# A change to a kernel

A Trainium2 kernel in raw Bass. Each change is traced through the code before it is run; then its result is given, and at the end why.

## The inputs

From the reference program:

~~~python
D_MODEL = 1024
BATCH = 1
SEQ = 256
DEPTH = 2
N_A_LAYERS = DEPTH // 2
N_B_LAYERS = DEPTH - N_A_LAYERS
PLE_DIM = 256
SSM_DIM = D_MODEL
SSM_GROUP_DIM = 16
SSM_GROUPS = SSM_DIM // SSM_GROUP_DIM
SSM_STATE = 64
SSM_CHUNK = 128
N_HEADS = 8
HEAD_DIM = 64
Q_BLOCK = 128
REL_BUCKETS = 32
REL_MAX_EXACT = REL_BUCKETS // 2
REL_MAX_DIST = 128
D_FF = 2816
CONV_WIDTH = 3
NEG_INF = -1e30
EPS = 1e-6
A_HEADS = 8
A_KV_HEADS = 2
A_WIDTH = A_HEADS * HEAD_DIM
A_KV_WIDTH = A_KV_HEADS * HEAD_DIM
IDX_HEADS = 4
IDX_DIM = 64
IDX_SCALE = (IDX_HEADS * IDX_DIM) ** -0.5
TOPK_MAX = 256
POOL_WINDOWS = (2, 4, 8, 16)
POOL_GROUP = 128
POOL_WIDTH = POOL_GROUP * len(POOL_WINDOWS)
EVEN_MIX_WIDTH = A_WIDTH + POOL_WIDTH
EVEN_IN_COLS = A_WIDTH + 2 * A_KV_WIDTH + IDX_HEADS * IDX_DIM + IDX_DIM + IDX_HEADS + POOL_WIDTH
C_HEADS = 16
C_WIDTH = C_HEADS * HEAD_DIM
D_FF_2 = -(-8 * D_MODEL // (3 * 256)) * 256
N_EVEN = (DEPTH + 1) // 2
N_ODD = DEPTH // 2
def setup_inputs(seed=0):
    out = dict(first_inputs(seed))
    for name, value in second_inputs(seed + 1).items():
        if name != "x":
            out[name + "_2"] = value
    return out
def setup_inputs(seed=0):
    import zlib
    import numpy as np
    out = dict(_drawn_inputs(seed))
    spreads = {}
    factors = {'ssm_norm': 3.835,
     'ssm_lambda_re': 8.0,
     'lambda_q1': 3.418,
     'lambda_k1': 4.62,
     'lambda_q2': 2.94,
     'lambda_k2': 4.326,
     'ple_norm': 3.691,
     'ev_q_norm_g_2': 8.0,
     'ev_k_norm_g_2': 8.0}
    for name, (base, spread) in spreads.items():
        noise = np.random.default_rng([zlib.crc32(name.encode()), seed]).standard_normal(out[name].shape)
        drawn = base * np.exp(spread * noise) if base else spread * noise
        out[name] = __import__('jax').numpy.asarray(drawn.astype(out[name].dtype))
    for name, factor in factors.items():
        out[name] = (out[name] * factor).astype(out[name].dtype)
    return out
~~~

## The kernel

This version passes the check below. Parts that the changes do not touch are left out, as marked.

~~~python
import math
from contextlib import ExitStack
import numpy as np
import concourse.bass as bass
from concourse import mybir
P = 128
D = 1024
T = 256
KT = D // P
TT = T // P
FF = 2816
STEPS = FF // (2 * P)
GROUPS, GDIM, STATE = 64, 16, 64
PAIRS = GROUPS // 2
HEADS, HD = 8, 64
# ... lines 16 to 20 left out
ROUND = 1.5 * 2.0 ** 23
LAM_INIT = 0.8 - 0.6 * math.exp(-0.3)
TWO_PI = 6.2831850
RING = 6
SPLIT = 3
QUARTERS = 4
# ... lines 27 to 29 left out
START, BANK, N_SLOTS, _u = {}, {}, 0, 0
for _name, _n in STAGES:
    START[_name], BANK[_name] = N_SLOTS, _u
    N_SLOTS += _n
    _u += {"ffn": 2 * STEPS, "ple": 4}.get(_name[:3], _n)
# ... lines 35 to 41 stand in the diff
COLS, _c = {}, 0
for _name, _n in [("gain", len(GAINS) * KT), ("conv", 2 * 22 * 8), ("dskip", KT), ("qk", 2),
                  ("subln", 1), ("evqk", 2), ("lam", 4), ("pscale", 4), ("ones", P),
                  ("ident", P)]:
# ... lines 46 to 49 left out
class Count:
    def __init__(self, sem):
        self.sem, self.n, self.i, self.per = sem, 0, None, 0
    def value(self):
        return self.n if self.i is None else self.i * self.per + self.n
# ... lines 55 to 59 left out
class Counts:
    def __init__(self, eng, sems):
        self.eng, self.sems, self.c = eng, sems, {}
    def of(self, name):
        if name not in self.c:
            self.c[name] = Count(self.sems(name))
        return self.c[name]
    def up(self, ins, name):
        c = self.of(name)
        c.n += 1
        ins.then_inc(c.sem, 1)
    def up_and_wait(self, ins, name):
        self.up(ins, name)
        self.eng.wait_ge(self.of(name).sem, self.of(name).value())
    def tell(self, name):
        c = self.of(name)
        c.n += 1
        self.eng.sem_inc(c.sem, 1)
    def wait(self, name, k=1):
        c = self.of(name)
        c.n += k
        self.eng.wait_ge(c.sem, c.value())
# ... lines 82 to 88 left out
def program(nc, a, out):
    f32, f32r = mybir.dt.float32, mybir.dt.float32r
    ALU, ACT, AX = mybir.AluOpType, mybir.ActivationFunctionType, mybir.AxisListType
    ctx = ExitStack()
    with ctx:
# ... lines 94 to 99 stand in the diff
        sq = sb("sq", [P, KT, T])
        par = sb("par", [P, N_COLS])
        rstd = sb("rstd", [P, T])
        tok = sb("tok", [P, 4])
        little = sb("little", [P, 8])
# ... lines 105 to 115 stand in the diff
        aux = [side[:, i] for i in range(2)]
        eps, neg_lam, sub_g, lam_e = little[:, 0:1], little[:, 1:2], little[:, 2:3], little[:, 3:5]
        def pcol(name, lo=0, n=None):
            s, e = COLS[name]
            return par[:, s + lo:(s + lo + n) if n else e]
        ident, ones = pcol("ident"), pcol("ones")
# ... lines 122 to 124 left out
        def sem(name):
            if name not in sems:
                sems[name] = ctx.enter_context(nc.semaphore(name))
            return sems[name]
        ring_full = [sem(f"ring_full{i}") for i in range(RING)]
        DMAS = ["par", "x", "s5_par", "s5_mat", "s5_c", "s5_t", "pe0", "pe1", "bias_oh", "bias_w",
                "bias_r", "halves", "causal", "stickmask", "outd"]
        dma = {n: sem(f"dma_{n}") for n in DMAS}
        def carve(*sizes):
            at, views = 0, []
            for shape in sizes:
                n = int(np.prod(shape))
                v = mix[:, at:at + n]
                if len(shape) == 2:
                    v = v.rearrange("p (a b) -> p a b", a=shape[0])
                if len(shape) == 3:
                    v = v.rearrange("p (a b c) -> p a b c", a=shape[0], b=shape[1])
                views.append(v)
# ... lines 143 to 158 stand in the diff
            (KT, T), (KT, T), (TT, D), (HEADS, T), (3, 2 * T), (2, 2 * T), (2, 2 * T), (2, T),
            (2, 2 * T), (64,), (P,))
        at = KT * T * 2 + TT * D + HEADS * T + 12 * T + 8 * T + 64 + P
        d_sq_r = mix_r[:, at:at + 4 * T].rearrange("p (a b) -> p a b", a=2)
# ... lines 163 to 171 left out
        at = 256 + 256 + 4 * T + 3 * T + 5 * 2 * T
        e_sq_r = mix_r[:, at:at + 4 * T].rearrange("p (a b) -> p a b", a=2)
        at += 2 * 2 * T
        e_half_r = mix_r[:, at:at + P]
# ... lines 176 to 188 stand in the diff
            return opnd[SET[name]][:, 1]
        block = ctx.enter_context(nc.Block())
        @block.sync
        def _(sp):
            def load(r, slot):
# ... lines 194 to 201 stand in the diff
                    sp.wait_ge(sem("w_ready"), i * RING + (r + 1))
                    load(r, bass.ds(i * RING + (RING + r), 1))
            for s in range(RING * (turns + 1), N_SLOTS):
                sp.wait_ge(sem("w_ready"), s - RING + 1)
                load(s % RING, slice(s, s + 1))
            c = Counts(sp, sem)
            for m in range(KT):
                c.wait("x_ready", 8 * 9 + 1 if m == 0 else 1)
                sp.dma_start(out[m], x[:, m]).then_inc(dma["outd"], 16)
            sp.wait_ge(dma["outd"], 16 * KT)
        @block.gpsimd
        def _(pool):
            c = Counts(pool, sem)
            def low_part(s, k=0):
                c.wait("w_hi_ready")
                r, b = (s + k) % RING, (s + k) % SPLIT
                for q in range(QUARTERS):
                    cols = slice(q * 2048 // QUARTERS, (q + 1) * 2048 // QUARTERS)
# ... lines 220 to 265 stand in the diff
                    c.enter(i, w_hi_ready=RING, w_ready=RING)
                    for k in range(RING):
                        low_part(first, k)
# ... lines 269 to 273 left out
            src, dst = e_u, e_pb
            for g in range(4):
                wdt = 2 ** g
                c.up_and_wait(nc.gpsimd.tensor_tensor(dst[:, g:, 16:], src[:, g:, 16:], src[:, g:, 16 - wdt:16 + T - wdt],
                                                      ALU.add), "pool_step")
                src, dst = dst, e_pa if g % 2 == 0 else e_pb
# ... lines 280 to 283 left out
            pool.wait_ge(sem("pool_step"), c.of("pool_step").value())
# ... lines 285 to 287 left out
        def _(act):
# ... lines 289 to 295 left out
                    act.wait_ge(sem("mm_done"), dyn * RING + (s - SPLIT + 1))
                c.up(A(w_hi[:, s % SPLIT], ring[:, s % RING], ACT.Copy), "w_hi_ready")
            def high_parts_to(s):
                while ahead[0] <= min(s, N_SLOTS - 1):
                    high_part(ahead[0])
                    ahead[0] += 1
# ... lines 302 to 306 left out
            def from_psum(name, m, src, buf, scale=1.0):
                b = buf[:, m % 2]
                if m >= 2:
                    act.wait_ge(sem("lo_ready"), KT * UNIT[name] + m - 1)
                c.up_and_wait(A(b, src, ACT.Copy, scale=scale), "act_step")
                c.up(A(hi(name)[:, m], b, ACT.Copy), "hi_ready")
            def rms(tokens=False):
                nc.scalar.preload_act_table_set("natural_log_exp_and_others")
                c.wait("ssq")
                c.up_and_wait(A(rstd[:], aux[1][:, 0:T], ACT.Ln, scale=1.0 / D, bias=eps), "act_step")
                c.up(A(rstd[:], rstd[:], ACT.Exp, scale=-0.5), "rstd")
                if tokens:
# ... lines 319 to 379 stand in the diff
                c.up(A(hi(name)[:, m], x[:, m], ACT.Copy, scale=gain(name, m)), "hi_ready")
            for m in range(KT):
                s = START["glu"] + m
                high_parts_to(s + 2)
                act.wait_ge(sem("mm_done"), s + 1)
# ... lines 385 to 387 left out
                operand_tile("ffn0", m)
            def ffn(l, end):
# ... lines 390 to 395 left out
                def slot(k, i=None):
# ... lines 397 to 400 left out
                    j, part = (0, k) if k < 2 else ((k + 1) // 3, (k - 2) % 3)
# ... lines 402 to 465 left out
            def attn_copy(n, at, per):
                nk = n % 2 + 1
                c.wait("at_ps")
                src = up[n % 2][:].rearrange("p a t -> p (a t)").rearrange("p (j k q) -> p j k q", j=per, k=4 // per)
                for j in range(per):
                    t = (n // 2) % 2
                    dst = at[:, per * t + j].rearrange("p (k q) -> p k q", k=2)[:, 0:nk, (n % 2) * P:(n % 2) * P + P]
# ... lines 473 to 582 left out
        def _(dve):
            c = Counts(dve, sem)
            V = nc.vector
            def step(ins):
                c.up_and_wait(ins, "dve_step")
            def low_tile(name, m, squares=True):
                c.wait("hi_ready")
# ... lines 590 to 593 left out
            def low_of(name, m, buf):
                c.wait("hi_ready")
                c.up(V.tensor_tensor(lo(name)[:, m], buf[:, m % 2], hi(name)[:, m].bitcast(f32), ALU.subtract),
                     "lo_ready")
            def add_square(m):
                c.wait("sq_ready")
                if m > 1:
                    dve.wait_ge(sem("sq_sum"), c.of("sq_sum").value())
                if m:
                    c.up(V.tensor_tensor(sq[:, 0], sq[:, 0], sq[:, m], ALU.add), "sq_sum")
            def over_rms(dst, u):
# ... lines 605 to 761 stand in the diff
                step(V.tensor_tensor(f_h[:, 0], up[m % 2][:, 0], f_gg[:, 0], ALU.mult))
                c.tell("up_free")
                c.up_and_wait(V.tensor_tensor(x[:, m], x[:, m], f_h[:, 0], ALU.add), "x_ready")
                if m:
                    low_tile("ffn0", m - 1)
            low_tile("ffn0", KT - 1)
            def ffn(l, end):
# ... lines 769 to 773 left out
                c.wait("rstd")
                def tile(s, k, u, i, n, parity, part):
                    dve.wait_ge(sem("mm_done"), s + k + 1 if i is None else i * 6 + (s + k + 1))
                    if conv:
                        over_rms(f_u[:, 0:2, 2:258], u)
                        for t, o in ((0, gate_ps), (1, val_ps)):
# ... lines 780 to 788 left out
                            ins = V.scalar_tensor_tensor(o, f_u[:, t, 0:256], w4[0], o, ALU.mult, ALU.add)
# ... lines 790 to 833 left out
                    dve.wait_ge(sem("mm_done"), S + g + 2)
# ... lines 835 to 851 left out
                    dve.wait_ge(sem("mm_done"), S + g + 1)
# ... lines 853 to 860 left out
                dve.wait_ge(sem("mm_done"), s + 1)
# ... lines 862 to 864 left out
                dve.wait_ge(sem("mm_done"), s + 1)
# ... lines 866 to 909 left out
            def diff_normed(n):
                c.wait("hn_rstd")
                dst = (d_k if n % 2 == 0 else d_q)[:, 2 * (n // 2):2 * (n // 2) + 2]
# ... lines 913 to 942 left out
                    c.up(V.scalar_tensor_tensor(lo("diff")[:, h], sq[:, h], sub_g, hi("diff")[:, h].bitcast(f32),
                                                ALU.mult, ALU.subtract), "lo_ready")
# ... lines 945 to 951 left out
            dve.wait_ge(sem("mm_done"), S + 1)
# ... lines 953 to 969 left out
                dve.wait_ge(sem("mm_done"), S + 6 + g)
# ... lines 971 to 998 left out
            dve.wait_ge(sem("mm_done"), S + 3)
# ... lines 1000 to 1026 left out
            for n in range(8):
                dve.wait_ge(sem("mm_done"), S + 5 + n)
                dst = (k_k if n % 2 == 0 else k_q)[:, 2 * (n // 2):2 * (n // 2) + 2]
# ... lines 1030 to 1060 left out
        def _(pe):
            c = Counts(pe, sem)
            MM = nc.tensor.matmul
            used = [0]
            def slot_ready(s, i=None):
                pe.wait_ge(sem("w_ready"), s + 1 if i is None else i * 6 + (s + 1))
            def bank(i=None, loop_uses=0):
                u = used[0]
                used[0] += 1
                if u >= 2:
                    pe.wait_ge(sem("up_free"), u - 1 if i is None else i * 4 + (u - 1))
                return up[u % 2]
            def three(o, l_hi, l_lo, r_hi, r_lo, start, stop):
                MM(o, l_hi, r_hi, start=start, stop=False, skip_group_check=True)
                MM(o, l_lo, r_hi, start=False, stop=False, skip_group_check=True)
                return MM(o, l_hi, r_lo, start=False, stop=stop, skip_group_check=True)
# ... lines 1077 to 1131 left out
            def rms(tokens=False, adds=KT - 1):
                c.wait("sq_sum", adds)
                ins = MM(aux[1][:, 0:T], ones, sq[:, 0], start=True, stop=True)
                if tokens:
                    for t in range(TT):
                        ins = MM(aux[0][:, t:t + 1], sq[:, 0, t * P:(t + 1) * P], ones[:, 0:1], start=True, stop=True)
                c.up(ins, "ssq")
            pe.wait_ge(dma["par"], 16)
            c.wait("lam_prod")
# ... lines 1141 to 1193 stand in the diff
                up_slot("s5", S + m)
            def ffn(l, name):
# ... lines 1196 to 1344 left out
            pe.wait_ge(sem("up_free"), BANK["evout"])
# ... lines 1346 to 1368 left out
                        pe.wait_ge(sem("hi_ready"), KT * UNIT["mixed"] + h - 1)
# ... lines 1370 to 1424 left out
                        pe.wait_ge(sem("hi_ready"), KT * UNIT["stick"] + m - 1)
# ... lines 1426 to 1454 left out
    glu = i["ssm_w_glu"][0]
# ... lines 1456 to 1464 left out
    kv, wq = i["kv_w"], i["attn_w_q"][0]
# ... lines 1466 to 1507 left out
    lam = np.zeros((P, 4), f)
# ... lines 1509 to 1553 left out
~~~

## The check

Each version is built for the chip and then run in the instruction-level simulator with its race detector on. The run must end, and the outputs must be finite and agree with the reference within bounds. A version can fail by a data race, a semaphore race, a deadlock, NaN or inf, wrong values, a read of memory that it has not written, or a refusal by the build. The simulator fills memory that was never written with NaN and refuses most reads of bytes that still belong to an earlier tile.

## Change 1, to the kernel above

~~~diff
--- before.py
+++ after.py
@@ -35,7 +35,7 @@
 UNITS = ["ssm", "s5", "ffn0", "ple0", "kv", "q", "diff", "ffn1", "ple1", "even", "mixed", "ffn2",
          "odd", "stick", "ffn3"]
 UNIT = {n: i for i, n in enumerate(UNITS)}
-SET = dict(ssm=2, s5=1, ffn0=0, ple0=0, kv=1, q=0, diff=1, ffn1=0, ple1=0, even=1, mixed=1,
+SET = dict(ssm=1, s5=1, ffn0=0, ple0=0, kv=1, q=0, diff=1, ffn1=0, ple1=0, even=1, mixed=1,
            ffn2=0, odd=0, stick=1, ffn3=0)
 GAINS = ["ssm", "ffn0", "ple0", "kv", "q", "ffn1", "ple1", "even", "ffn2", "odd", "ffn3"]
 GAIN = {n: i for i, n in enumerate(GAINS)}
@@ -94,6 +94,8 @@
         def sb(name, shape, dt=f32):
             return ctx.enter_context(nc.sbuf_tensor(name, shape, dt))
         ring = sb("ring", [P, RING, 2048])
+        with nc.sbuf_tensor("s5_work", [P, 2, SPLIT, 2048], f32) as s5_work:
+            pass
         w_hi = sb("w_hi", [P, SPLIT, 2048], f32r)
         w_lo = sb("w_lo", [P, SPLIT, 2048], f32r)
         x = sb("x", [P, KT, T])
@@ -105,11 +107,9 @@
         with nc.sbuf_tensor("mix_r", [P, MIX], f32r) as mix_r:
             pass
         mix = sb("mix", [P, MIX])
-        with nc.sbuf_tensor("opnd_first", [P, 2, KT, T], f32r) as opnd_first:
+        with nc.sbuf_tensor("s5_cm", [P, 2, 2, PAIRS, 32], f32) as s5_cm:
             pass
-        with nc.sbuf_tensor("s5_area", [P, 2, 2 * KT, T], f32) as s5_area:
-            pass
-        opnd = [sb(f"opnd{i}", [P, 2, KT, T], f32r) for i in range(2)] + [opnd_first]
+        opnd = [sb(f"opnd{i}", [P, 2, KT, T], f32r) for i in range(2)]
         acc = ctx.enter_context(nc.psum_tensor("acc", [P, 4, 512], f32))
         up = [ctx.enter_context(nc.psum_tensor(f"up{i}", [P, 2, T], f32)) for i in range(2)]
         side = ctx.enter_context(nc.psum_tensor("side", [P, 2, 512], f32))
@@ -143,16 +143,22 @@
                 at += n
             assert at <= MIX, at
             return views
-        (s_cs, s_sn, s_p, s_c, s_b, s_y, s_tmat, s_prep, s_mag, s_phi, s_e, s_t, s_init) = carve(
-            (PAIRS, P), (PAIRS, P), (2, 2, 2 * T), (2, PAIRS, 32), (2, KT, P), (2, T), (P,), (3, PAIRS), (PAIRS,),
-            (PAIRS,), (3, PAIRS), (2, 2, 2), (2, 2))
-        s_p = s_p.rearrange("p a e (k t) -> p a e k t", k=2)
-        s_work = s_y.rearrange("p a (b c) -> p (a b) c", c=PAIRS)
-        s_m = s5_area[:, 0].rearrange("p k t -> p (k t)").rearrange(
-            "p (m e k t) -> p m e k t", m=4, e=2, k=2)
-        s_raw = s5_area[:, 1].rearrange("p (a h k) t -> p a h (k t)", a=2, h=2)[:, :, 1].rearrange(
-            "p a (b c) -> p a b c", b=PAIRS)
-        s_cf = s_p[:, 0].rearrange("p e k t -> p (e k t)").rearrange("p (b c) -> p b c", b=PAIRS)
+        (s_cs, s_sn, s_in, s_k0, s_y, s_tmat, s_prep, s_small, s_r) = carve(
+            (PAIRS, P), (PAIRS, P), (2, 2, KT * P), (KT, P), (2, T), (P,), (3, PAIRS), (20, PAIRS), (4, P))
+        def batches(v):
+            return v.rearrange("p (n k a t) -> p n k a t", n=2, k=2, t=P)
+        s_z, s_m = batches(s5_work[:, 0, 2]), batches(s5_work[:, 1, 2])
+        s_pc, s_ps = batches(s5_work[:, 0, 0]), batches(s5_work[:, 1, 0])
+        def flat(v):
+            return v.rearrange("p a b -> p (a b)")
+        def halves(v):
+            return v.rearrange("p (k a b) -> p k a b", k=2, b=32)
+        s_craw, s_t0, s_t1 = halves(flat(s_cs)[:, 0:2048]), halves(flat(s_cs)[:, 2048:4096]), halves(flat(s_sn)[:, 0:2048])
+        s_bt, s_ab = halves(ring[:, 5]), halves(ring[:, 0])
+        def batch_order(v):
+            return v.rearrange("p (m q i) -> p m i q", m=4, i=2)
+        def pair_order(v):
+            return v.rearrange("p (m i q) -> p m i q", m=4, i=2)
         (f_u, f_c, f_gg, f_h, f_pe) = carve((4, 258), (4, T), (2, T), (2, T), (4, T))
         gate_ps, val_ps, h_ps = side[:, 0, 0:T], side[:, 1, 0:T], side[:, 1, T:2 * T]
         (d_k, d_q, d_v, d_bias, d_tmp, d_sq, d_l, d_a, d_at, d_st, d_half) = carve(
@@ -176,13 +182,8 @@
         e_pb = e_tmp.rearrange("p a b -> p (a b)")[:, 0:4 * (16 + T)].rearrange("p (a b) -> p a b", a=4)
         (k_k, k_q, k_v, k_mask, k_tri, k_z, k_t, k_b, k_a, k_out) = carve(
             (KT, T), (KT, T), (TT, D), (384,), (P,), (6, 384), (2, 384), (2, 384), (2, 384), (2, T))
-        b_hi, b_lo = (v[:, START["w_in"] + 2].rearrange("p (r m c) -> p r m c", r=2, m=KT) for v in (w_hi, w_lo))
-        def by_chunk(v):
-            return v.rearrange("p e k (c t) -> p e (k c) t", c=2)
-        def chunks(v):
-            return v.rearrange("p e (c t) -> p e c t", c=2)
-        def local(table, n, k):
-            return table[:, 2 * n:2 * n + 2].unsqueeze(2).broadcast_to([P, 2, k, P])
+        def by_parity(v):
+            return v.rearrange("p (j s) -> p s j", s=2)
         def hi(name):
             return opnd[SET[name]][:, 0]
         def lo(name):
@@ -194,8 +195,10 @@
                 sp.dma_start(ring[:, r], a["stream"][slot].rearrange("a p n -> (a p) n")).then_inc(ring_full[r], 16)
             sp.dma_start(par[:], a["par"]).then_inc(dma["par"], 16)
             sp.dma_start(x[:], a["x"]).then_inc(dma["x"], 16)
-            for s in range(RING):
+            for s in range(RING - 1):
                 load(s, slice(s, s + 1))
+            sp.wait_ge(sem("k0_ps"), 1)
+            load(RING - 1, slice(RING - 1, RING))
             turns = N_SLOTS // RING - 1
             with sp.Fori(0, turns) as i:
                 for r in range(RING):
@@ -220,46 +223,19 @@
                     ins = nc.gpsimd.tensor_tensor(w_lo[:, b, cols], ring[:, r, cols], w_hi[:, b, cols].bitcast(f32),
                                                   ALU.subtract)
                 c.up(ins, "w_ready")
-            c.wait("w_hi_ready")
-            c.wait("w_ready")
-            for s in range(1, START["glu"]):
-                low_part(s)
-            pool.wait_ge(dma["s5_c"], 16)
-            c.wait("s5_f")
-            w = s_work
-            cr, ci = s_raw[:, 0], s_raw[:, 1]
-            fr = w[:, 9].unsqueeze(2).broadcast_to([P, PAIRS, 32])
-            fi = w[:, 10].unsqueeze(2).broadcast_to([P, PAIRS, 32])
-            for k, (f0, f1, op) in enumerate([(fr, fi, ALU.subtract), (fi, fr, ALU.add)]):
-                c.up(nc.gpsimd.tensor_tensor(s_c[:, k], cr, f0, ALU.mult), "pool_step")
-                c.up_and_wait(nc.gpsimd.tensor_tensor(s_cf, ci, f1, ALU.mult), "pool_step")
-                c.up_and_wait(nc.gpsimd.tensor_tensor(s_c[:, k], s_c[:, k], s_cf, op), "s5_c_ready")
-            def sums(n):
-                m, r = s_m[:, n % 3], s_m[:, 3]
+            c.up(nc.gpsimd.memset(s_k0, 0.0), "s5_zero")
+            c.up(nc.gpsimd.memset(s_r[:, :, 0:1], 0.0), "s5_zero")
+            for n in range(KT):
+                z, m = s_z[:, n % 2], s_m[:, n % 2]
                 c.wait("s5_prod", 2)
-                c.up(nc.gpsimd.tensor_tensor(m[:, :, 1], r[:, :, 0], m[:, :, 1], ALU.subtract), "s5_sum")
-                c.up(nc.gpsimd.tensor_tensor(m[:, :, 0], m[:, :, 0], r[:, :, 1], ALU.add), "s5_sum")
-            def products(n):
-                z = s_m[:, n % 3]
-                c.wait("s5_scan")
                 if n:
-                    c.wait("s5_y_cos")
-                c.up(nc.gpsimd.tensor_tensor(by_chunk(s_p[:, 0]), local(s_cs, n, 4), by_chunk(z), ALU.mult),
-                     "s5_out_pool")
-                if n:
-                    c.wait("s5_y")
-                c.up(nc.gpsimd.tensor_tensor(chunks(s_p[:, 1, :, 1]), local(s_sn, n, 2), chunks(z[:, :, 1]), ALU.mult),
-                     "s5_out_pool")
-            c.wait("s5_tables", 4)
-            for n in range(2 * KT + 1):
-                if n < 2 * KT:
-                    sums(n)
-                if n:
-                    products(n - 1)
-            c.wait("w_hi_ready")
-            c.wait("w_ready")
-            for s in range(START["glu"] + 1, START["glu"] + SPLIT):
-                low_part(s)
+                    c.wait("s5_p", 3)
+                c.up(nc.gpsimd.tensor_tensor(z[:, 0], z[:, 0], m[:, 1], ALU.add), "s5_sum")
+                c.up(nc.gpsimd.tensor_tensor(z[:, 1], m[:, 0], z[:, 1], ALU.subtract), "s5_sum")
+            first = START["glu"] + 2
+            c.wait("w_hi_ready", first)
+            c.wait("w_ready", first)
+            low_part(first)
             def low_parts(first, end):
                 turns = (end - first) // RING
                 with pool.Fori(0, turns) as i:
@@ -319,61 +295,75 @@
                     c.up_and_wait(A(tok[:, 2:4], aux[0][:, 0:2], ACT.Ln, scale=1.0 / D, bias=eps), "act_step")
                     c.up(A(tok[:, 2:4], tok[:, 2:4], ACT.Exp, scale=-0.5), "rstd_tok")
             act.dma_start(s_prep, a["s5_par"]).then_inc(dma["s5_par"], 16)
+            act.dma_start(s_in[:, 1], a["s5_b"].rearrange("p r m t -> p r (m t)")).then_inc(dma["s5_mat"], 16)
             act.dma_start(s_tmat, a["tmat"]).then_inc(dma["s5_t"], 16)
+            act.dma_start(s_craw, a["s5_c"]).then_inc(dma["s5_c"], 16)
             act.wait_ge(dma["s5_par"], 16)
-            w = s_work
+            w = s_small
             c.up(A(w[:, 0], s_prep[:, 2], ACT.Exp), "dt")
             c.wait("s5_mu")
-            c.up(A(s_mag, w[:, 1], ACT.Exp), "mag")
+            c.up(A(w[:, 8], w[:, 1], ACT.Exp), "mag")
+            c.up(A(batch_order(w[:, 9]), pair_order(w[:, 1]), ACT.Exp, scale=2.0), "mag")
+            c.wait("s5_turn")
+            c.up(A(w[:, 6], w[:, 4], ACT.Sin, scale=TWO_PI), "s5_sc")
+            c.up(A(w[:, 7], w[:, 4], ACT.Sin, scale=TWO_PI / 2), "s5_sc")
             act.wait_ge(dma["par"], 16)
             act.wait_ge(dma["x"], 16)
             for m in range(KT):
                 c.up(A(hi("ssm")[:, m], x[:, m], ACT.Copy, scale=gain("ssm", m)), "hi_ready")
-            high_parts_to(1)
+            high_parts_to(0)
             for m in range(KT):
                 c.up(A(sq[:, m], x[:, m], ACT.Square), "sq_ready")
-            act.dma_start(s_raw, a["s5_c"]).then_inc(dma["s5_c"], 16)
-            act.dma_start(s_b, a["s5_b"]).then_inc(dma["s5_mat"], 16)
+            high_parts_to(2)
+            for r in range(2):
+                c.wait("s5_bt_ps")
+                src = acc[:, 2 * r:2 * r + 2].rearrange("p a (b c) -> p (a b) c", c=32)
+                c.up(A(s_bt[:, r], src, ACT.Copy, scale=1.0 - 2.0 * r), "s5_bt")
             c.wait("lam_sum")
             c.up(A(lam_e, aux[1][:, 0:2], ACT.Exp), "lam_exp")
-            high_parts_to(2)
-            c.wait("s5_turn")
-            c.up(A(w[:, 4], s_phi, ACT.Sin, scale=TWO_PI), "s5_sc")
-            c.up(A(w[:, 5], s_phi, ACT.Sin, scale=TWO_PI / 2), "s5_sc")
-            c.up(A(s_e[:, 2], w[:, 12], ACT.Sin, scale=TWO_PI), "s5_sc")
-            c.up(A(w[:, 13], w[:, 12], ACT.Sin, scale=TWO_PI / 2), "s5_sc")
+            c.wait("eps")
+            rms()
+            high_parts_to(3)
             def s5_tables(g):
                 q = slice(8 * g, 8 * g + 8)
                 c.wait("s5_frac")
                 c.up_and_wait(A(s_cs[:, q], s_sn[:, q], ACT.Sin, scale=TWO_PI / 2), "s5_sin")
                 c.up(A(s_sn[:, q], s_sn[:, q], ACT.Sin, scale=TWO_PI), "s5_sin")
-                c.up(A(s_cs[:, q], s_cs[:, q], ACT.Square), "s5_half")
+                c.up_and_wait(A(s_cs[:, q], s_cs[:, q], ACT.Square), "s5_sin")
+                c.up(A(s_cs[:, q], s_cs[:, q], ACT.Copy, scale=-2.0, bias=1.0), "s5_tables")
+            def decay(n):
+                if n:
+                    c.wait("s5_scan", 2)
+                src = w[:, 9, 4 * n:4 * n + 4].unsqueeze(2).broadcast_to([P, 4, P - 1])
+                c.up(A(s_r[:, :, 1:P], src, ACT.Copy), "s5_r")
             s5_tables(0)
-            c.wait("eps")
-            rms()
-            high_parts_to(3)
-            s5_tables(1)
-            def u_high(m):
-                act.wait_ge(sem("up_free"), m // 2 + 1)
-                c.up(A(hi("s5")[:, m], sq[:, m], ACT.Copy), "u_hi")
-            for m in range(4):
-                u_high(m)
-            s5_tables(2)
-            s5_tables(3)
-            act.wait_ge(dma["s5_mat"], 16)
-            act.wait_ge(sem("mm_done"), 3)
-            c.up(A(b_hi, s_b, ACT.Copy), "b_hi")
+            for r in range(2):
+                c.wait("s5_ab_ps")
+                c.up(A(s_in[:, 0, r], acc[:, 2 * r:2 * r + 2].rearrange("p a b -> p (a b)"), ACT.Copy), "s5_ab_sb")
+            c.wait("k0_ps")
+            act.wait_ge(sem("s5_zero"), 2)
+            for q in range(4):
+                r = slice(32 * q, 32 * q + 32)
+                c.up(A(s_k0[r, :, r], side[r, 0, 0:T].rearrange("p (m c) -> p m c", c=32), ACT.Copy), "k0_sb")
+            for g in range(1, 4):
+                s5_tables(g)
             high_parts_to(START["glu"])
-            c.wait("s5_c_ready", 2)
-            for m in range(4, KT):
-                u_high(m)
-            for m in range(KT):
-                if m == KT - 2:
-                    act.wait_ge(sem("s5_bu"), 2 * KT)
-                    high_parts_to(START["glu"] + SPLIT - 1)
+            def s5_act(m):
                 c.wait("s5_ysum")
-                c.up_and_wait(A(s_y[:, 1], s_y[:, 0], ACT.Gelu_apprx_tanh), "act_step")
-                c.up(A(hi("s5")[:, m], s_y[:, 1], ACT.Copy), "hi_ready")
+                b = s_y[:, m % 2]
+                c.up_and_wait(A(b, b, ACT.Gelu_apprx_tanh), "act_step")
+                c.up(A(hi("s5")[:, m], b, ACT.Copy), "hi_ready")
+            for n in range(KT):
+                decay(n)
+                if n >= 3 and n % 2:
+                    s5_act(n - 3)
+                    s5_act(n - 2)
+            act.wait_ge(sem("s5_p"), 3 * KT)
+            high_parts_to(START["glu"] + 1)
+            s5_act(KT - 2)
+            act.wait_ge(sem("s5_y"), KT)
+            high_parts_to(START["glu"] + 2)
+            s5_act(KT - 1)
             def operand_tile(name, m):
                 c.wait("x_ready")
                 c.up(A(sq[:, m], x[:, m], ACT.Square), "sq_ready")
@@ -605,157 +595,150 @@
                 c.up_and_wait(V.tensor_tensor(dst, up[u][:], rstd[:].unsqueeze(1).broadcast_to([P, 2, T]), ALU.mult),
                               "up_free")
             c.up(V.memset(eps, EPS), "eps")
-            w = s_work
+            w = s_small
             lr, li = s_prep[:, 0], s_prep[:, 1]
-            def less_whole_turns(dst, src, tmp):
-                step(V.tensor_scalar(tmp, src, ROUND, -ROUND, ALU.add, ALU.add))
-                step(V.tensor_tensor(dst, src, tmp, ALU.subtract))
+            TTo, STT = V.tensor_tensor, V.scalar_tensor_tensor
+            def also(ins):
+                c.up(ins, "dve_step")
             dve.wait_ge(dma["s5_par"], 16)
             c.wait("dt")
-            c.up_and_wait(V.tensor_tensor(w[:, 1], lr, w[:, 0], ALU.mult), "s5_mu")
-            step(V.tensor_tensor(w[:, 2], li, w[:, 0], ALU.mult))
-            step(V.tensor_scalar(w[:, 2], w[:, 2], 1.0 / (2.0 * math.pi), None, ALU.mult))
-            less_whole_turns(s_phi, w[:, 2], w[:, 3])
-            step(V.tensor_scalar(w[:, 12], s_phi, float(P), None, ALU.mult))
-            less_whole_turns(w[:, 12], w[:, 12], w[:, 3])
+            c.up_and_wait(TTo(w[:, 1], lr, w[:, 0], ALU.mult), "s5_mu")
+            also(TTo(w[:, 2], li, w[:, 0], ALU.mult))
+            step(TTo(w[:, 17], lr, lr, ALU.mult))
+            also(V.tensor_scalar(w[:, 2], w[:, 2], 1.0 / (2.0 * math.pi), None, ALU.mult))
+            step(TTo(w[:, 18], li, li, ALU.mult))
+            also(V.tensor_scalar(w[:, 3], w[:, 2], ROUND, -ROUND, ALU.add, ALU.add))
+            step(TTo(w[:, 17], w[:, 17], w[:, 18], ALU.add))
+            step(TTo(w[:, 4], w[:, 2], w[:, 3], ALU.subtract))
             c.tell("s5_turn")
+            also(V.tensor_scalar(w[:, 2], w[:, 4], 2.0, None, ALU.mult))
+            step(V.reciprocal(w[:, 17], w[:, 17]))
+            step(V.tensor_scalar(w[:, 3], w[:, 2], ROUND, -ROUND, ALU.add, ALU.add))
+            step(TTo(batch_order(w[:, 5]), pair_order(w[:, 2]), pair_order(w[:, 3]), ALU.subtract))
             dve.wait_ge(dma["par"], 16)
-            step(V.tensor_tensor(tok[:, 0:2], pcol("lam")[:, 0:2], pcol("lam")[:, 2:4], ALU.mult))
+            step(TTo(tok[:, 0:2], pcol("lam")[:, 0:2], pcol("lam")[:, 2:4], ALU.mult))
             c.up(V.tensor_scalar(sub_g, pcol("subln"), 1.0 - LAM_INIT, None, ALU.mult), "lam_prod")
-            def s5_turns(g):
-                q = slice(8 * g, 8 * g + 8)
-                step(V.tensor_tensor(s_cs[:, q], s_tmat.unsqueeze(1).broadcast_to([P, 8, P]),
-                                     s_phi[:, q].unsqueeze(2).broadcast_to([P, 8, P]), ALU.mult))
-                less_whole_turns(s_sn[:, q], s_cs[:, q], s_sn[:, q])
-                c.tell("s5_frac")
-            def s5_cosines(g):
-                q = slice(8 * g, 8 * g + 8)
-                c.wait("s5_half")
-                step(V.tensor_scalar(s_cs[:, q], s_cs[:, q], -2.0, 1.0, ALU.mult, ALU.add))
-                c.tell("s5_tables")
-            def s5_u_low(g):
-                c.wait("u_hi", 2)
-                q = slice(2 * g, 2 * g + 2)
-                c.up(V.tensor_tensor(lo("s5")[:, q], sq[:, q], hi("s5")[:, q].bitcast(f32), ALU.subtract), "u_lo")
+            def w_low(s):
+                c.wait("w_hi_ready")
+                c.up(TTo(w_lo[:, s % SPLIT], ring[:, s % RING], w_hi[:, s % SPLIT].bitcast(f32), ALU.subtract), "w_ready")
+            def evacuate(s):
+                dve.wait_ge(sem("mm_done"), START["w_in"] + s + 1)
+                dst = sq[:, 2 * s:2 * s + 2].rearrange("p a (s j) -> p a s j", s=2)
+                src = up[s % 2][:].rearrange("p a (j s) -> p a s j", s=2)
+                r = by_parity(rstd[:]).unsqueeze(1).broadcast_to([P, 2, 2, P])
+                c.up_and_wait(TTo(dst, src, r, ALU.mult), "up_free")
+            def complex_product(dst0, dst1, src, f0, f1, op0, op1, name):
+                g0, g1 = (w[:, f].unsqueeze(1).unsqueeze(3).broadcast_to([P, 2, PAIRS, 32]) for f in (f0, f1))
+                also(TTo(s_t0, src, g0, ALU.mult))
+                step(TTo(s_t1, src, g1, ALU.mult))
+                c.up(TTo(dst0, s_t0[:, 0], s_t1[:, 1], op0), name)
+                c.up_and_wait(TTo(dst1, s_t1[:, 0], s_t0[:, 1], op1), name)
             dve.wait_ge(dma["x"], 16)
             for m in range(KT):
                 low_tile("ssm", m, squares=False)
-            c.wait("w_hi_ready")
-            c.up(V.tensor_tensor(w_lo[:, 0], ring[:, 0], w_hi[:, 0].bitcast(f32), ALU.subtract), "w_ready")
-            dve.wait_ge(dma["s5_t"], 16)
-            s5_turns(0)
+            w_low(0)
+            c.wait("mag", 2)
+            c.wait("s5_sc", 2)
+            step(TTo(w[:, 16], w[:, 7], w[:, 7], ALU.mult))
+            also(V.tensor_scalar(w[:, 16], w[:, 16], -2.0, 1.0, ALU.mult, ALU.add))
+            step(TTo(w[:, 11], w[:, 6], w[:, 8], ALU.mult))
+            also(TTo(w[:, 10], w[:, 16], w[:, 8], ALU.mult))
+            step(TTo(w[:, 19], w[:, 11], li, ALU.mult))
+            also(STT(w[:, 18], w[:, 10], -1.0, lr, ALU.add, ALU.mult))
+            step(TTo(w[:, 2], w[:, 11], lr, ALU.mult))
+            also(TTo(w[:, 18], w[:, 18], w[:, 19], ALU.add))
+            step(STT(w[:, 3], w[:, 10], -1.0, li, ALU.add, ALU.mult))
+            also(TTo(w[:, 12], w[:, 18], w[:, 17], ALU.mult))
+            step(TTo(w[:, 2], w[:, 2], w[:, 3], ALU.subtract))
+            also(TTo(w[:, 18], w[:, 12], w[:, 10], ALU.mult))
+            step(TTo(w[:, 13], w[:, 2], w[:, 17], ALU.mult))
+            also(TTo(w[:, 2], w[:, 12], w[:, 11], ALU.mult))
+            also(TTo(w[:, 19], w[:, 13], w[:, 11], ALU.mult))
+            step(TTo(w[:, 3], w[:, 13], w[:, 10], ALU.mult))
+            also(TTo(w[:, 14], w[:, 18], w[:, 19], ALU.subtract))
+            step(TTo(w[:, 15], w[:, 2], w[:, 3], ALU.add))
             c.wait("sq_ready", KT)
             for h in (4, 2, 1):
-                c.up_and_wait(V.tensor_tensor(sq[:, 0:h], sq[:, 0:h], sq[:, h:2 * h], ALU.add), "sq_sum")
-            s5_turns(1)
+                c.up_and_wait(TTo(sq[:, 0:h], sq[:, 0:h], sq[:, h:2 * h], ALU.add), "sq_sum")
+            w_low(1)
+            w_low(2)
+            dve.wait_ge(dma["s5_c"], 16)
+            c.wait("s5_bt", 2)
+            complex_product(s_ab[:, 0], s_ab[:, 1], s_bt, 10, 11, ALU.add, ALU.subtract, "s5_ab")
             c.wait("lam_exp")
-            step(V.tensor_tensor(neg_lam, little[:, 4:5], little[:, 3:4], ALU.subtract))
+            step(TTo(neg_lam, little[:, 4:5], little[:, 3:4], ALU.subtract))
             step(V.tensor_scalar(neg_lam, neg_lam, -LAM_INIT, None, ALU.add))
-            for s in range(4):
-                if s == 0:
-                    c.wait("mag")
-                    c.wait("s5_sc", 4)
-                    step(V.tensor_tensor(w[:, 6], w[:, 5], w[:, 5], ALU.mult))
-                    step(V.tensor_scalar(w[:, 6], w[:, 6], -2.0, 1.0, ALU.mult, ALU.add))
-                    step(V.tensor_tensor(w[:, 6], w[:, 6], s_mag, ALU.mult))
-                    step(V.tensor_scalar(w[:, 6], w[:, 6], -1.0, None, ALU.add))
-                    step(V.tensor_tensor(w[:, 7], w[:, 4], s_mag, ALU.mult))
-                    step(V.tensor_tensor(w[:, 8], lr, lr, ALU.mult))
-                    step(V.tensor_tensor(w[:, 9], li, li, ALU.mult))
-                    step(V.tensor_tensor(w[:, 8], w[:, 8], w[:, 9], ALU.add))
-                    step(V.reciprocal(w[:, 8], w[:, 8]))
-                    step(V.tensor_tensor(w[:, 9], w[:, 6], lr, ALU.mult))
-                    step(V.tensor_tensor(w[:, 10], w[:, 7], li, ALU.mult))
-                    step(V.tensor_tensor(w[:, 9], w[:, 9], w[:, 10], ALU.add))
-                    step(V.tensor_tensor(w[:, 9], w[:, 9], w[:, 8], ALU.mult))
-                    step(V.tensor_tensor(w[:, 10], w[:, 7], lr, ALU.mult))
-                    step(V.tensor_tensor(w[:, 11], w[:, 6], li, ALU.mult))
-                    step(V.tensor_tensor(w[:, 10], w[:, 10], w[:, 11], ALU.subtract))
-                    step(V.tensor_tensor(w[:, 10], w[:, 10], w[:, 8], ALU.mult))
-                    step(V.tensor_tensor(w[:, 13], w[:, 13], w[:, 13], ALU.mult))
-                    step(V.tensor_scalar(s_e[:, 0], w[:, 13], -2.0, 1.0, ALU.mult, ALU.add))
-                    step(V.tensor_scalar(s_e[:, 1], s_e[:, 2], -1.0, None, ALU.mult))
-                    c.tell("s5_f")
-                    c.wait("rstd")
-                if s == 2:
-                    s5_turns(2)
-                    s5_turns(3)
-                dve.wait_ge(sem("mm_done"), START["w_in"] + s + 1)
-                over_rms(sq[:, 2 * s:2 * s + 2], s % 2)
-                if s == 2:
-                    s5_cosines(0)
-                    s5_cosines(1)
-                    s5_u_low(0)
-                    s5_u_low(1)
-                    s5_cosines(2)
-                    c.wait("b_hi")
-                    c.up(V.tensor_tensor(b_lo, s_b, b_hi.bitcast(f32), ALU.subtract), "b_lo")
-            s5_cosines(3)
+            c.wait("rstd")
+            evacuate(0)
+            w_low(3)
+            complex_product(s5_cm[:, 0, 0], s5_cm[:, 1, 0], s_craw, 12, 13, ALU.subtract, ALU.add, "s5_cm")
+            evacuate(1)
+            complex_product(s5_cm[:, 0, 1], s5_cm[:, 1, 1], s_craw, 14, 15, ALU.subtract, ALU.add, "s5_cm")
+            evacuate(2)
+            dve.wait_ge(dma["s5_t"], 16)
+            for g in range(4):
+                q = slice(8 * g, 8 * g + 8)
+                step(TTo(s_cs[:, q], s_tmat.unsqueeze(1).broadcast_to([P, 8, P]),
+                         w[:, 5, q].unsqueeze(2).broadcast_to([P, 8, P]), ALU.mult))
+                step(V.tensor_scalar(s_sn[:, q], s_cs[:, q], ROUND, -ROUND, ALU.add, ALU.add))
+                step(TTo(s_sn[:, q], s_cs[:, q], s_sn[:, q], ALU.subtract))
+                c.tell("s5_frac")
+                if g == 2:
+                    w_low(4)
+            evacuate(3)
+            def both(table, n):
+                return table[:, 4 * n:4 * n + 4].unsqueeze(1).broadcast_to([P, 2, 4, P])
             def s5_products(n):
+                if n % 2 == 0:
+                    c.wait("s5_tables")
                 c.wait("s5_bu")
-                if n:
-                    c.wait("s5_sum", 2)
-                if n >= 3:
-                    c.wait("s5_out_pool", 2)
-                bu = acc[:, 2 * (n % 2):2 * (n % 2) + 2].rearrange("p e (k t) -> p e k t", t=P)
-                c.up(V.tensor_tensor(by_chunk(s_m[:, n % 3]), local(s_cs, n, 4), bu, ALU.mult), "s5_prod")
-                c.up(V.tensor_tensor(by_chunk(s_m[:, 3]), local(s_sn, n, 4), bu, ALU.mult), "s5_prod")
-            def s5_scans(n):
-                z = s_m[:, n % 3]
-                def scans(chunk):
-                    q = slice(chunk * P, chunk * P + P)
-                    for e in range(2):
-                        r = s_mag[:, 2 * n + e:2 * n + e + 1].broadcast_to([P, P])
-                        for k in range(2):
-                            ins = V.tensor_tensor_scan(z[:, e, k, q], r, z[:, e, k, q],
-                                                       s_init[:, e, k:k + 1] if chunk else 0.0, ALU.mult, ALU.add)
-                            c.up(ins, "s5_scanned")
-                    dve.wait_ge(sem("s5_scanned"), c.of("s5_scanned").value())
-                scans(0)
-                end = z[:, :, :, P - 1]
-                turn = s_e[:, :, 2 * n:2 * n + 2]
-                c.up(V.tensor_tensor(s_t[:, 0], end, turn[:, 0].unsqueeze(2).broadcast_to([P, 2, 2]), ALU.mult), "dve_step")
-                step(V.tensor_tensor(s_t[:, 1], end, turn[:, 1:3].rearrange("p k e -> p e k"), ALU.mult))
-                c.up(V.tensor_tensor(s_init[:, :, 0], s_t[:, 0, :, 0], s_t[:, 1, :, 1], ALU.add), "dve_step")
-                step(V.tensor_tensor(s_init[:, :, 1], s_t[:, 0, :, 1], s_t[:, 1, :, 0], ALU.add))
-                scans(1)
-                c.tell("s5_scan")
+                b = n % 2
+                bu = acc[:, 2 * b:2 * b + 2].rearrange("p e (i k t) -> p k (e i) t", i=2, k=2)
+                cs, sn = (both(t, n) for t in (s_cs, s_sn))
+                c.up(TTo(s_z[:, b], cs, bu, ALU.mult), "s5_prod")
+                c.up(TTo(s_m[:, b], sn, bu, ALU.mult), "s5_prod")
+            def s5_scan(n):
+                c.wait("s5_sum", 2)
+                c.wait("s5_r")
+                for k in range(2):
+                    z = flat(s_z[:, n % 2, k])
+                    ins = V.tensor_tensor_scan(z, flat(s_r), z, 0.0, ALU.mult, ALU.add)
+                    c.up(ins, "s5_scan")
+                dve.wait_ge(sem("s5_scan"), 2 * n + 2)
             def s5_back(n):
-                if n:
+                if n >= 2:
                     c.wait("s5_y")
-                for e in range(2):
-                    c.up(V.scalar_tensor_tensor(chunks(s_p[:, 1, e, 0].unsqueeze(1))[:, 0],
-                                                chunks(s_m[:, n % 3, e, 0].unsqueeze(1))[:, 0], -1.0,
-                                                local(s_sn, n, 2)[:, e], ALU.mult, ALU.mult), "s5_out_dve")
+                b = n % 2
+                z, sn = s_z[:, b], s_sn[:, 4 * n:4 * n + 4]
+                c.up(TTo(s_pc[:, b], both(s_cs, n), z, ALU.mult), "s5_p")
+                c.up(STT(s_ps[:, b, 0], z[:, 0], -1.0, sn, ALU.mult, ALU.mult), "s5_p")
+                c.up(TTo(s_ps[:, b, 1], z[:, 1], sn, ALU.mult), "s5_p")
+            def y_bank(m):
+                return up[m % 2][:, 0] if m % 4 < 2 else side[:, m % 2, 0:T]
             def s5_output(m):
-                dve.wait_ge(sem("s5_y"), 2 * m + 2)
-                c.up_and_wait(V.scalar_tensor_tensor(s_y[:, 0], sq[:, m], pcol("dskip", m, 1), aux[m % 2][:, 0:T],
-                                                     ALU.mult, ALU.add), "s5_ysum")
+                dve.wait_ge(sem("s5_y"), 2 * (m // 2) + 2)
+                c.up(STT(by_parity(s_y[:, m % 2]), sq[:, m].rearrange("p (s j) -> p s j", s=2), pcol("dskip", m, 1),
+                         y_bank(m).rearrange("p (s j) -> p s j", s=2), ALU.mult, ALU.add), "s5_ysum")
             def s5_low(m):
                 c.wait("hi_ready")
-                c.up(V.tensor_tensor(lo("s5")[:, m], s_y[:, 1], hi("s5")[:, m].bitcast(f32), ALU.subtract), "lo_ready")
-            for n in range(2 * KT + 1):
-                if n < 2 * KT:
-                    s5_products(n)
-                else:
-                    c.wait("s5_sum", 2)
-                if n:
-                    s5_scans(n - 1)
-                    if n == 1:
-                        c.wait("s5_c_ready", 2)
-                    s5_back(n - 1)
-                if n in (3, 5):
-                    s5_u_low(n // 2 + 1)
-                if n >= 4 and n % 2 == 0:
-                    s5_output(n // 2 - 2)
-                if n >= 5 and n % 2:
-                    s5_low(n // 2 - 2)
-            s = START["glu"]
-            c.wait("w_hi_ready", 4)
-            c.up(V.tensor_tensor(w_lo[:, s % SPLIT], ring[:, s % RING], w_hi[:, s % SPLIT].bitcast(f32), ALU.subtract),
-                 "w_ready")
+                c.up(TTo(lo("s5")[:, m], s_y[:, m % 2], hi("s5")[:, m].bitcast(f32), ALU.subtract), "lo_ready")
+            dve.wait_ge(sem("s5_zero"), 2)
+            s5_products(0)
+            for n in range(KT):
+                if n + 1 < KT:
+                    s5_products(n + 1)
+                s5_scan(n)
+                s5_back(n)
+                if n >= 2 and n % 2 == 0:
+                    s5_output(n - 2)
+                    s5_output(n - 1)
+                if n >= 3 and n % 2:
+                    s5_low(n - 3)
+                    s5_low(n - 2)
+            w_low(START["glu"] + 1)
+            s5_output(KT - 2)
+            s5_output(KT - 1)
             s5_low(KT - 2)
-            s5_output(KT - 1)
             s5_low(KT - 1)
             for m in range(KT):
                 c.wait("gated")
@@ -1141,53 +1124,86 @@
             c.up(MM(aux[1][:, 0:2], ones, tok[:, 0:2], start=True, stop=True), "lam_sum")
             S = START["w_in"]
             up_slot("ssm", S, fresh=True)
+            pe.wait_ge(dma["s5_mat"], 16)
+            for r in range(2):
+                for m in range(KT):
+                    o = acc[:, 2 * r + m // 4, (m % 4) * P:(m % 4) * P + P]
+                    ins = nc.tensor.transpose(o, s_in[:, 1, r, m * P:(m + 1) * P], ident)
+                c.up(ins, "s5_bt_ps")
             c.wait("lam_exp")
             rms(adds=3)
             up_slot("ssm", S + 1)
             up_slot("ssm", S + 2)
             up_slot("ssm", S + 3)
-            c.wait("b_lo")
+            c.wait("s5_ab", 2)
+            for r in range(2):
+                for m in range(KT):
+                    o = acc[:, 2 * r + m // 4, (m % 4) * P:(m % 4) * P + P]
+                    ins = nc.tensor.transpose(o, s_ab[:, r, 4 * m:4 * m + 4].rearrange("p a b -> p (a b)"), ident)
+                c.up(ins, "s5_ab_ps")
+            c.wait("s5_cm", 2)
+            for m in range(KT):
+                for r in range(2):
+                    for q in range(4):
+                        ins = MM(side[32 * q:32 * q + 32, 0, 32 * m:32 * m + 32], s_bt[:, r, 4 * m + q],
+                                 s5_cm[:, r, 0, 4 * m + q], start=(r == 0), stop=(r == 1),
+                                 tile_position=(0, 32 * q), skip_group_check=True)
+            c.up(ins, "k0_ps")
             def s5_in(n):
-                m, b = n // 2, n % 2
-                if n % 4 == 0:
-                    c.wait("u_lo")
+                M, b = n // 2, n % 2
+                if b == 0:
+                    c.wait("up_free")
                 if n >= 2:
                     c.wait("s5_prod", 2)
-                for e in range(2):
-                    r = slice(32 * (2 * b + e), 32 * (2 * b + e) + 32)
-                    for k in range(2):
-                        ins = three(acc[:, 2 * b + e, k * T:(k + 1) * T], b_hi[r, k, m], b_lo[r, k, m],
-                                    hi("s5")[r, m], lo("s5")[r, m], True, True)
+                for s in range(2):
+                    for i in range(2):
+                        for r in range(2):
+                            for e in range(2):
+                                q, m = 2 * b + e, 2 * M + i
+                                rows = slice(32 * q, 32 * q + 32)
+                                at = (2 * i + r) * P
+                                ins = MM(acc[:, q, at:at + P], s_in[rows, s, r, m * P:(m + 1) * P],
+                                         sq[rows, m, s * P:(s + 1) * P], start=(s == 0 and i == 0 and r == 0),
+                                         stop=(s == 1), skip_group_check=True)
                 c.up(ins, "s5_bu")
             def s5_out(n):
-                m, b = n // 2, n % 2
-                c.wait("s5_out_pool")
-                if n % 2 == 0 and m >= 2:
-                    c.wait("s5_ysum")
-                for part, order in ((0, (0, 1)), (1, (1, 0))):
-                    for e in range(2):
-                        q = 2 * b + e
-                        for k in range(2):
-                            ins = MM(aux[m % 2][32 * q:32 * q + 32, 0:T], s_c[:, order[k], 2 * n + e],
-                                     s_p[:, part, e, k], start=(part == 0 and k == 0), stop=(part == 1 and k == 1),
-                                     tile_position=(0, 32 * q), skip_group_check=True)
-                    if part == 0:
-                        c.up(ins, "s5_y_cos")
-                        c.wait("s5_out_dve", 2)
-                        c.wait("s5_out_pool")
+                M, b = n // 2, n % 2
+                def bank(i):
+                    return up[i][:, 0] if M % 2 == 0 else side[:, i, 0:T]
+                if b == 0:
+                    if M >= 2:
+                        c.wait("s5_ysum", 2)
+                    for i in range(2):
+                        MM(bank(i)[:, 0:P], s_k0[:, 2 * M + i], sq[:, 2 * M + i, 0:P], start=True, stop=False,
+                           skip_group_check=True)
+                c.wait("s5_p", 3)
+                for i in range(2):
+                    for k, v in enumerate((s_pc[:, n % 2, 0], s_pc[:, n % 2, 1], s_ps[:, n % 2, 1],
+                                           s_ps[:, n % 2, 0])):
+                        for odd in range(2):
+                            for e in range(2):
+                                q = 2 * b + e
+                                pair, cols = 4 * (2 * M + i) + q, slice(32 * q, 32 * q + 32)
+                                o = bank(i)[cols, P:T] if odd else bank(i)[cols, 1:P]
+                                rhs = v[:, 2 * e + i] if odd else v[:, 2 * e + i, 0:P - 1]
+                                ins = MM(o, s5_cm[:, k % 2, 1 - odd, pair], rhs, start=False, stop=(k == 3),
+                                         tile_position=(0, 32 * q), skip_group_check=True)
                 c.up(ins, "s5_y")
+            c.wait("s5_ab_sb", 2)
             s5_in(0)
             s5_in(1)
-            for n in range(2 * KT + 1):
-                if n + 2 < 2 * KT:
+            c.wait("k0_sb", 4)
+            pe.wait_ge(sem("up_free"), 4)
+            for n in range(KT):
+                if n + 2 < KT:
                     s5_in(n + 2)
-                if n == 1:
-                    c.wait("s5_c_ready", 2)
-                if n == 2 * KT:
+                if n == 0:
+                    c.wait("s5_cm", 2)
+                if n == KT - 1:
+                    c.wait("s5_ysum", 2)
                     o = begin_slot(START["glu"])
                     slot_part("s5", START["glu"], o, range(4))
-                if n:
-                    s5_out(n - 1)
+                s5_out(n)
             S = START["glu"]
             slot_part("s5", S, o, range(4, KT))
             for m in range(1, KT):
~~~

### Trace

**1. Hunks in order.**
- `SET`: ssm moves from operand set 2 to set 1, which s5 also uses.
- Allocation: `s5_work` is released so that `w_hi`/`w_lo` lie over it. `s5_cm` is released so that `opnd0` lies over it. `opnd_first` and `s5_area` go.
- `carve`: new views `s_in`, `s_k0`, `s_small`, `s_r` in `mix`. `s_bt` is in ring 5 and `s_ab` in ring 0.
- `by_parity` replaces the chunk helpers.
- SP: the load of ring 5 waits for `k0_ps`.
- Pool: two memsets, eight trips of sums, then one `low_part(6)` if glu starts at slot 4.
- ACT: new order of high parts, Sin tables, PSUM copies and decays.
- DVE: `w_low` for slots 0 to 4 and `START["glu"] + 1`; new coefficients, products, scans and outputs.
- PE: transposes into `acc`, a K0 product in `side[:, 0]`, plain fp32 `s5_in` and `s5_out`.

**2. Space and overlays.** New `mix` words: 4096 + 4096 + 4096 + 1024 + 512 + 128 + 96 + 640 + 512 = 15200. The old list gives 4096 + 4096 + 2048·3 + 512 + 128 + 96 + 32 + 32 + 96 + 8 + 4 = 15244. The new carve fits under the same `MIX`. `s5_cm` is 2·2·32·32·4 = 16384 bytes, exactly the 2·8·256·4 bytes of `opnd0`. `s5_work` is as large as `w_hi` plus `w_lo`. Nothing overflows.

**3. Shared operand set.** Can `hi("s5")` overwrite ssm operands that PE still reads? `s5_act` waits for `s5_ysum`, which lies behind `s5_y`, and PE issues `s5_out` after all four w_in slots and `pe.wait_ge(sem("up_free"), 4)`. It cannot.

**4. Ring overlays.** Can a DMA land on `s_ab` in ring 0 while PE transposes it? The refill of ring 0 stands on SP behind `sp.wait_ge(sem("k0_ps"), 1)`. PE raises `k0_ps` on the last K0 matmul, after the transposes, and the Trainium skill's TensorE page says that matmuls start and complete in program order. `s_bt` in ring 5 is protected by the same wait. Both close.

**5. Coefficients.** DVE pairs `also` with `step`. Both raise `dve_step`, and `step` waits for the total. For example `also(w10)` and `step(w19)` are both complete before `w18` reads `w10`. `w16` reads `w7` after `c.wait("s5_sc", 2)`. No unordered read appears in this list.

**6. PSUM and arithmetic.** `s5_in` has start only at s = i = r = 0. This clears the bank's bits, so the other column blocks overwrite first and accumulate at s = 1, as the Trainium skill's PSUM page describes. Each row tile q has its own bank `acc[:, q]`. In `s5_out` the K0 matmul clears the bank, columns P:T then overwrite, and columns 1:P add. The signs hold: Pool stores −zi in `z[:, 1]`, and `ps0` carries −1. Pair order 8M + 2q + i equals 4n + 2e + i. No fault in these.

**7. First trips up to the tables.** ACT issues `high_parts_to(0)`, then `high_parts_to(2)`, then after `rms()` `high_parts_to(3)`. That is four increments of `w_hi_ready`, for slots 0 to 3; slot 3 waits for mm_done ≥ 1. DVE matches them with `w_low(0)`, `w_low(1)`, `w_low(2)` and, after `evacuate(0)`, `w_low(3)`. Each calls `c.wait("w_hi_ready")`, so the thresholds are 1, 2, 3 and 4. All are met.

PE uses w_ready 1 to 4 for w_in. Bank uses 2 and 3 need up_free 1 and 2, given by `evacuate(0)` and `evacuate(1)`. DVE's `evacuate(2)` needs the third w_in slot, which PE reaches. So DVE enters its table loop.

**8. The table loop, by hand.** DVE writes `s_cs`, `s_sn` and then:
- g = 0: `c.tell("s5_frac")`, value 1.
- g = 1: value 2.
- g = 2: value 3, then `if g == 2: w_low(4)`.

The last calls `c.wait("w_hi_ready")` a fifth time, so the threshold is 5. Who raises `w_hi_ready` from 4 to 5?

Only `high_part` on ACT raises it (`c.up(A(w_hi[:, s % SPLIT], ...), "w_hi_ready")`). After `high_parts_to(3)`, ACT runs `s5_tables(0)`, the two `s5_ab_sb` copies, the four `k0_sb` copies, and then:

`for g in range(1, 4): s5_tables(g)`
`high_parts_to(START["glu"])`

The fifth high part therefore stands behind `s5_tables(3)`. Does any call inside that loop advance it? The body of `s5_tables` is printed in full: a wait on `s5_frac`, two Sin, a Square and a Copy. It does not.

**9. The other half.** `s5_tables(3)` is the fourth `c.wait("s5_frac")`, with threshold 4. Only DVE's `tell` raises it, and the fourth tell is in trip g = 3, after `w_low(4)` of trip g = 2. At this point `s5_frac` = 3 and `w_hi_ready` = 4. DVE waits for `w_hi_ready` ≥ 5, and ACT waits for `s5_frac` ≥ 4.

**10. Can another engine break this?** Pool only waits on `w_hi_ready`. SP and PE do not raise either semaphore in the printed lines. The start of `ahead` is left out, but `w_low(0)` to `w_low(3)` pair with the four parts, and a start past 0 would give fewer increments, not more. ACT's earlier waits are all reachable: `s5_frac` 1 comes in g = 0; `s5_ab_ps` and `k0_ps` come after PE's slot 3, with `s5_ab` and two `s5_cm` increments already given; `s5_zero` comes from Pool's first instructions. So ACT reaches `s5_tables(3)` and DVE reaches `w_low(4)` on every schedule.

**11. What remains behind it.** `evacuate(3)` never runs, so `up_free` stays at 3 and PE stops at the latest at `pe.wait_ge(sem("up_free"), 4)`. Pool stops at its first `c.wait("s5_prod", 2)`. `out` is never stored. Later places, briefly: slot 5 goes into `w_hi` buffer 2 after `s5_p` ≥ 24, slot 6 into buffer 0 after `s5_y` ≥ 8, and DVE's six plus Pool's one low parts give the same seven as before. They hold, but are not reached.

**12. Weighing.** One fault was found, and it is certain on every schedule: a cycle between DVE's `w_low(4)` at g = 2 and ACT's `s5_tables(3)` ahead of `high_parts_to(START["glu"])`. No earlier race, refusal or unwritten read was found on the way there. The forecast is a hang.

Verdict before the run: it deadlocks (chance of passing: 3 in 100).

### Result

The version deadlocked.

~~~text
DeadlockException: Deadlock detected!
simulate(): machine quiescent with 15 timeline(s) still parked — deadlock:
  Core 0: DVE waits for ACT, ACT waits for DVE.
  The program has branches, so an instruction said to be still to come may never run.
  Core 0: DVE is stuck at I-2199 (TensorTensor, kernel.py:623): w_hi_ready (Sem128) is 4 and must be >= 5. ACT I-458 (Activation, kernel.py:273) woul
~~~

## Trying a fix

Steps 8 and 9 found this fault. The cut message names DVE at `w_hi_ready` 4 of 5, which is `w_low(4)` in trip g = 2. ACT must pass `s5_tables(3)` first. A repair must issue all four `s5_frac` tells before that wait, so the call moves behind the loop.

~~~diff
--- before.py
+++ after.py
@@ -684,6 +684,5 @@
                 step(TTo(s_sn[:, q], s_cs[:, q], s_sn[:, q], ALU.subtract))
                 c.tell("s5_frac")
-                if g == 2:
-                    w_low(4)
+            w_low(4)
             evacuate(3)
             def both(table, n):
~~~

The fourth tell now precedes the wait, so ACT can finish `s5_tables(3)` and raise `w_hi_ready` to 5. Nothing ACT needs there depends on `evacuate(3)`. The low-part count stays the same, and slot 4 uses buffer 1, outside the `s5_work` views. PE's wait for `up_free` 4 is met afterwards. The remaining risk is a second fault in the unreached scan and output section; its counts and buffer reuses look consistent by hand. Chance of passing: 88 in 100.

The patched version failed with a data race.

~~~text
RaceCondition: Single-core race (core 0)
WRITE(s5_work) without proper synchronization with prior op READ(s5_work) which is DVE instruction #86, but this WRITE is only synchronized with DVE instructions through #85.
Prior Instruction I-2223 : DVE TensorTensor wait:S[s5_scan]>=2 out=[dt.float32@s5_work_set:[[12288, 128], [1, 1024]]] in=[dt.float32@mix_set:[[15264, 128], [0, 2], [1, 512]], dt.float32@s5_work_set+4096:[[12288, 128], [1, 1024]]] op=AluOpType.mult  update:S[s5_p]++1
Current Instruction I-2228 : DVE TensorTensor wait:S[s5_bu]>=3 out=[dt.float32@s5_work_set+4096:[[12288, 128], [1, 1024]]] in=[dt.float32@mix_set+1024:[[15264, 128], [0, 2], [1, 512]], dt.float32@acc_set:[[2048, 128], [128, 2], [256, 4], [1, 128]]] op=AluOpType.mult  update:S[s5_prod]++1
~~~

### A second try, on top of the first

The first fault is gone: DVE now reaches the scan section, and a race that the deadlock hid shows. The reader I-2223 is the `s5_pc` product of `s5_back(0)`, which reads `s_z[:, 0]` at word 4096 of `s5_work` and raises `s5_p`. The writer I-2228, waiting for `s5_bu` 3, is `s5_products(2)`, which refills that buffer. `s5_products(n + 1)` precedes `s5_scan(n)`, so nothing waits for the reads of `s5_back(n - 1)`; program order alone leaves DVE known only through #85. The new two-buffer loop set this off. A wait for `s5_p` 3(n - 1) supplies the order. `s5_output(6)` has the same slip: it overwrites `s_y[:, 0]` right after `s5_low(4)` reads it, with no wait covering that read. A wait for the issued `lo_ready` total closes it.

~~~diff
--- before.py
+++ after.py
@@ -692,4 +692,6 @@
                     c.wait("s5_tables")
                 c.wait("s5_bu")
+                if n >= 2:
+                    dve.wait_ge(sem("s5_p"), 3 * (n - 1))
                 b = n % 2
                 bu = acc[:, 2 * b:2 * b + 2].rearrange("p e (i k t) -> p k (e i) t", i=2, k=2)
@@ -717,4 +719,5 @@
             def s5_output(m):
                 dve.wait_ge(sem("s5_y"), 2 * (m // 2) + 2)
+                dve.wait_ge(sem("lo_ready"), c.of("lo_ready").value())
                 c.up(STT(by_parity(s_y[:, m % 2]), sq[:, m].rearrange("p (s j) -> p s j", s=2), pcol("dskip", m, 1),
                          y_bank(m).rearrange("p (s j) -> p s j", s=2), ALU.mult, ALU.add), "s5_ysum")
~~~

Before `s5_products(n)`, DVE has issued exactly 3(n - 1) `s5_p` increments, and the `lo_ready` total likewise counts its own earlier instructions, so neither wait can block forever. Each covers the reads before the overwrite. No buffer or increment changes. In the other overlays, buffer 0 is guarded by `s5_y`, and buffer 2 by `s5_p` 24 and `s5_sum`. What weighs against it is an unseen fault in the late glu hand-over or in the numbers. Chance of passing: 77 in 100.

The patched version passed the check.

The passing run confirms the order for `w_low(4)` and, after the shown race, the `s5_p` wait. The patched version, not run on a chip, removes the deadlock and the reported race and gives up the low part inside the table loop. The first try's "must" is false: `high_parts_to(START["glu"])` before `s5_tables(3)` would serve too. "Right after `s5_low(4)`" skips `s5_low(5)` and `w_low(START["glu"] + 1)`. The `lo_ready` wait rests partly on the left-out `slot_part` and is unproven; before earlier outputs it adds order that scan waits already give.

## Why change 1 failed

The deciding rule comes from the code: each stream meets its waits in order. In the first passing kernel, DVE told all four `s5_frac` without needing the glu slot's high part, and took that slot's low part after the scans. The Trainium skill's page on debugging hangs lists unsatisfiable semaphore waits as a cause of hangs, so a chip would hang too (not run).

The second fault has its own rule: the race detector does not take program order on DVE as completion. Such an overwrite needs a wait or an explicit drain: a wait on the reader's increment, or on that of a later compute instruction of that engine; the wait may also reach it through another engine that has itself waited for it. Whether a chip would spoil `s_z` here is not shown: DVE takes its instructions in order, and the two `s_ps` products stand between the reported read and the overwrite, so the `s5_p` wait may serve the check alone. The first kernel kept three buffers, `s_m[:, n % 3]`, so the scan wait of a later trip stood between `s5_back(n - 3)` and `s5_products(n)`. With two buffers and the products ahead of the scan, that wait comes too late. The old output wrote `s_y[:, 0]` while the low part read `s_y[:, 1]`, so these two never met.

The trace in hindsight. The forecast of a hang was right, and steps 8 and 9 decided it. Step 8 took the glu slot as number 4, and step 10 leaned on the left-out start of `ahead`; the value 4 in the message settles that four high parts were issued. That no other engine raises the semaphore is also settled by the reported wait of DVE and ACT on each other.

The trace did not look at DVE's reuse of `s_z` in `s5_products` and of `s_y` in `s5_output`. The run after the first try showed the first of these to be a race behind the hang, so step 12's search, which covered only the way to the hang, left it open. The patched version runs to the end with right values, which bears out the places that steps 2 to 6 and 11 pass as sound. No run had the `s5_p` wait without the `lo_ready` wait, so whether the reuse of `s_y` needed its own wait is not shown.

To carry over. When a change moves a weight slot's low part into a loop that also feeds the engine of its high part, list both engines' waits and increments trip by trip, and check that the producing half is issued before any wait that needs a later trip of the consumer. When it also drops a buffer from a rotation, check again which wait stands between the last read and the overwrite, on the same engine too.
